# A change to a kernel

A Trainium2 kernel in Tile. Each change is traced through the code before it is run; then its result is given, and at the end why.

## The inputs

From the reference program:

~~~python
D_MODEL = 1024
BATCH = 1
SEQ = 256
DEPTH = 2
CHUNK = 64
Q_BLOCK = 128
N_BRANCH = 3
BRANCH_W = D_MODEL
EPS = 1e-6
FOX_HD = 64
FOX_HEADS = BRANCH_W // FOX_HD
SSM_HD = 64
SSM_HEADS = BRANCH_W // SSM_HD
SSM_W = SSM_HEADS * SSM_HD
SSM_GROUPS = 4
SSM_STATE = 128
SSM_CONV_K = 4
SSM_CONV_DIM = SSM_W + 2 * SSM_GROUPS * SSM_STATE
DIFF_HD = 64
DIFF_HEADS = BRANCH_W // (2 * DIFF_HD)
DIFF_QK_W = DIFF_HEADS * 2 * DIFF_HD
DIFF_V_W = DIFF_HEADS * 2 * DIFF_HD
ROPE_THETA = 500000.0
ROT_DIM = DIFF_HD // 4
SPLIT_SIZES = (
    BRANCH_W, BRANCH_W, BRANCH_W, FOX_HEADS, BRANCH_W,
    SSM_W, SSM_CONV_DIM, SSM_HEADS,
    DIFF_QK_W, DIFF_QK_W, DIFF_V_W, DIFF_V_W,
    N_BRANCH * D_MODEL,
)
N_IN = sum(SPLIT_SIZES)
kernel_name = 'hybrid_fox_ssd_diffattn_streaming'
_drawn_inputs = setup_inputs
def setup_inputs(seed: int = 0) -> dict:
    key = jax.random.key(seed)
    ks = jax.random.split(key, 16)
    f32 = jnp.float32
    x = jax.random.normal(ks[0], (BATCH, SEQ, D_MODEL), f32)
    norm_w = 1.0 + 0.02 * jax.random.normal(ks[1], (DEPTH, D_MODEL), f32)
    w_in = jax.random.normal(ks[2], (DEPTH, D_MODEL, N_IN), f32) * D_MODEL ** -0.5
    b_forget = jax.random.uniform(ks[3], (DEPTH, FOX_HEADS), f32, minval=1.0, maxval=4.0)
    conv_w = jax.random.normal(ks[4], (DEPTH, SSM_CONV_K, SSM_CONV_DIM), f32) * SSM_CONV_K ** -0.5
    conv_b = 0.01 * jax.random.normal(ks[5], (DEPTH, SSM_CONV_DIM), f32)
    dt0 = jnp.exp(jax.random.uniform(ks[6], (DEPTH, SSM_HEADS), f32,
                                     minval=math.log(1e-3), maxval=math.log(1e-1)))
    dt_bias = dt0 + jnp.log(-jnp.expm1(-dt0))
    a_log = jnp.log(jax.random.uniform(ks[7], (DEPTH, SSM_HEADS), f32, minval=1.0, maxval=16.0))
    d_skip = 1.0 + 0.02 * jax.random.normal(ks[8], (DEPTH, SSM_HEADS), f32)
    ssm_norm_w = 1.0 + 0.02 * jax.random.normal(ks[9], (DEPTH, SSM_W), f32)
    diff_lambda = 0.1 * jax.random.normal(ks[10], (DEPTH, 4, DIFF_HD), f32)
    subln_w = 1.0 + 0.02 * jax.random.normal(ks[11], (DEPTH, 2 * DIFF_HD), f32)
    w_branch = jax.random.normal(ks[12], (DEPTH, N_BRANCH, BRANCH_W, D_MODEL), f32) * BRANCH_W ** -0.5
    w_out = jax.random.normal(ks[13], (DEPTH, D_MODEL, D_MODEL), f32) * D_MODEL ** -0.5
    final_norm_w = 1.0 + 0.02 * jax.random.normal(ks[14], (D_MODEL,), f32)
    return {'x': x, 'norm_w': norm_w, 'w_in': w_in, 'b_forget': b_forget, 'conv_w': conv_w,
            'conv_b': conv_b, 'dt_bias': dt_bias, 'a_log': a_log, 'd_skip': d_skip,
            'ssm_norm_w': ssm_norm_w, 'diff_lambda': diff_lambda, 'subln_w': subln_w,
            'w_branch': w_branch, 'w_out': w_out, 'final_norm_w': final_norm_w}
def setup_inputs(seed=0):
    import zlib
    import numpy as np
    out = dict(_drawn_inputs(seed))
    spreads = {}
    factors = {'conv_b': 5.626,
     'd_skip': 6.725,
     'ssm_norm_w': 4.139,
     'diff_lambda': 4.025,
     'subln_w': 8.0,
     'final_norm_w': 2.873}
    for name, (base, spread) in spreads.items():
        noise = np.random.default_rng([zlib.crc32(name.encode()), seed]).standard_normal(out[name].shape)
        drawn = base * np.exp(spread * noise) if base else spread * noise
        out[name] = jnp.asarray(drawn.astype(out[name].dtype))
    for name, factor in factors.items():
        out[name] = (out[name] * factor).astype(out[name].dtype)
    return out
~~~

## The kernel

This version passes the check below.

~~~python
import math
from contextlib import ExitStack
import numpy as np
import concourse.bass as bass
import concourse.tile as tile
from concourse import mybir
from concourse.masks import make_identity
from concourse._compat import with_exitstack
F32 = mybir.dt.float32
F32R = mybir.dt.float32r
AF = mybir.ActivationFunctionType
ALU = mybir.AluOpType
AX = mybir.AxisListType
P = 128
D = 1024
T = 256
DEPTH = 2
EPS = 1e-6
NEG = -1.0e30
BIG = 3.0e38
KT = D // P
UNITS = 4
KU = KT // UNITS
FQ, FK, FV, FF, FG = 0, 1024, 2048, 3072, 3088
SZ, SX, SB, SC, SDT = 4112, 5136, 6160, 6672, 7184
DQ, DK, DV, DG, MG = 7200, 8224, 9248, 10272, 11296
BUDGET = 3.0
URGENT = 3000
WARM = 24
BEHIND = 1
ACTSQ = (2, 4)
def rope_tables():
    pos = np.arange(T, dtype=np.float32)
    inv = np.float32(500000.0) ** (-np.arange(0, 16, 2, dtype=np.float32) / np.float32(16))
    ang = (pos[:, None] * inv[None, :]).astype(np.float32)
    c, s = np.cos(ang).T, np.sin(ang).T
    cos = np.tile(np.concatenate([c, c]), (8, 1))
    sin = np.tile(np.concatenate([-s, s]), (8, 1))
    return np.ascontiguousarray(np.stack([cos, sin], axis=1).astype(np.float32))
def chunk_list():
    names = []
    names += [("fv0", [("w", FV, 512)]), ("fv1", [("w", FV + 512, 272)]),
              ("fv2", [("w", FV + 784, 240), ("w", FF, 16), ("w", SDT, 16)])]
    col = dict(fq0=FQ, fk0=FK, fg0=FG, fq1=FQ + 512, fk1=FK + 512, fg1=FG + 512,
               sB=SB, sC=SC, sx0=SX, sx1=SX + 512, sz0=SZ, sz1=SZ + 512,
               dq0=DQ, dk0=DK, dv0=DV, dv1=DV + 512, dq1=DQ + 512, dk1=DK + 512, dg0=DG, dg1=DG + 512)
    col.update({f"mg{n}{c}": MG + n * D + 512 * c for n in range(3) for c in range(2)})
    order = ["fq0", "fk0", "fg0", "fq1", "fk1", "fg1", "sB", "sC", "sx0", "sx1", "mg00", "mg01", "wb00", "wb01",
             "sz0", "sz1", "dq0", "dk0", "dv0", "dv1", "dq1", "dk1", "dg0", "dg1",
             "mg10", "mg11", "wb10", "wb11", "mg20", "mg21", "wb20", "wb21", "wo0", "wo1"]
    for k in order:
        if k in col:
            names.append((k, [("w", col[k], 512)]))
        elif k[:2] == "wb":
            names.append((k, [("b" + k[2], 512 * int(k[3]), 512)]))
        else:
            names.append((k, [("o", 512 * int(k[2]), 512)]))
    out, off = [], 0
    for l in range(DEPTH):
        for k, parts in names:
            n = sum(p[2] for p in parts)
            out.append((l, k, parts, off, n))
            off += D * n
    return out, off
def pack_weights(w_in, w_branch, w_out):
    chunks, total = chunk_list()
    flat = np.empty(total, w_in.dtype)
    for l, k, parts, off, n in chunks:
        src = []
        for t, c, m in parts:
            a = w_in[l] if t == "w" else w_out[l] if t == "o" else w_branch[l, int(t[1])]
            src.append(a[:, c:c + m])
        a = np.concatenate(src, axis=1) if len(src) > 1 else src[0]
        flat[off:off + D * n] = a.reshape(UNITS, KU, P, n).transpose(0, 2, 1, 3).reshape(-1)
    return flat
def pack_small(conv_w, conv_b, ssm_norm_w, subln_w):
    rows = np.concatenate([conv_w.reshape(DEPTH, 64, P), conv_b.reshape(DEPTH, 16, P),
                           ssm_norm_w.reshape(DEPTH, 8, P), subln_w.reshape(DEPTH, 1, P)], axis=1)
    return np.ascontiguousarray(rows.transpose(0, 2, 1))
@with_exitstack
def trunk(ctx: ExitStack, tc: tile.TileContext, x, norm_w, weights, small, vectors,
          final_norm_w, rope_t, out):
    nc = tc.nc
    V, S, G, PE = nc.vector, nc.scalar, nc.gpsimd, nc.tensor
    const = ctx.enter_context(tc.tile_pool(name="const", bufs=1))
    wraw = ctx.enter_context(tc.tile_pool(name="wraw", bufs=4))
    wsp = ctx.enter_context(tc.tile_pool(name="wsp", bufs=8))
    ap = ctx.enter_context(tc.tile_pool(name="ap", bufs=20))
    sp = ctx.enter_context(tc.tile_pool(name="sp", bufs=5))
    tp = ctx.enter_context(tc.tile_pool(name="tp", bufs=2))
    sm = ctx.enter_context(tc.tile_pool(name="sm", bufs=2))
    dr = ctx.enter_context(tc.tile_pool(name="dr", bufs=1, space=bass.MemoryType.DRAM))
    pp = ctx.enter_context(tc.tile_pool(name="pp", bufs=3, space=bass.MemoryType.PSUM))
    pq = ctx.enter_context(tc.tile_pool(name="pq", bufs=3, space=bass.MemoryType.PSUM))
    pt = ctx.enter_context(tc.tile_pool(name="pt", bufs=2, space=bass.MemoryType.PSUM))
    SMALL = nc.sync
    def a4(shape=None):
        return ap.tile(shape or [P, 4, 256], F32, name="a4")
    def halves():
        return tuple([ap.tile([P, 4, 256], F32R, name="a4") for _ in range(2)] for _ in range(2))
    def at(half, kt):
        return half[kt // 4][:, kt % 4, :]
    def bank(pool, name):
        return pool.tile([P, 512], F32, name=name)
    ident = const.tile([P, P], F32, name="ident")
    upper = const.tile([P, P], F32, name="upper")
    ones = const.tile([P, P], F32, name="ones")
    bmask = const.tile([P, 384], F32, name="bmask")
    mhalf = const.tile([P, 8], F32, name="mhalf")
    rot = const.tile([P, 2, T], F32, name="rot")
    def constants():
        make_identity(nc, ident)
        G.memset(ones, 1.0)
        G.memset(upper, 1.0)
        G.affine_select(out=upper, in_=upper, pattern=[[1, P]], compare_op=ALU.is_ge,
                        fill=0.0, base=0, channel_multiplier=-1)
        G.memset(bmask, 0.0)
        G.memset(bmask[0:64, 64:P], NEG)
        G.memset(bmask[0:64, 320:384], NEG)
        G.memset(mhalf, -0.5)
    par = [dict() for _ in range(DEPTH)]
    def load_params(l):
        d = par[l]
        lam_init = 0.8 - 0.6 * math.exp(-0.3 * l)
        pT = const.tile([P, 89], F32, name=f"pT{l}")
        nc.sync.dma_start(pT, small[l])
        br = const.tile([P, 320], F32, name=f"br{l}")
        nc.sync.dma_start(br, vectors[l].partition_broadcast(P))
        V.tensor_scalar(out=pT[:, 0:80], in0=pT[:, 0:80], scalar1=0.5, scalar2=None, op0=ALU.mult)
        V.tensor_scalar(out=pT[:, 88:89], in0=pT[:, 88:89], scalar1=0.5 * (1.0 - lam_init),
                        scalar2=None, op0=ALU.mult)
        d["conv"] = lambda j, k: pT[:, k * 16 + j:k * 16 + j + 1]
        d["convb"] = lambda j: pT[:, 64 + j:65 + j]
        d["snw"] = lambda j: pT[:, 80 + j:81 + j]
        d["subln"] = pT[:, 88:89]
        d["bias"] = br[:, 0:32]
        S.activation(out=br[:, 32:48], in_=br[:, 32:48], func=AF.Exp)
        d["ea"] = br[:, 32:48]
        d["dskip"] = br[:, 48:64]
        lv = br[:, 64:320].rearrange("p (a d) -> p a d", d=64)
        ls = const.tile([P, 2], F32, name=f"ls{l}")
        V.tensor_tensor(out=lv[:, 0::2, :], in0=lv[:, 0::2, :], in1=lv[:, 1::2, :], op=ALU.mult)
        V.tensor_reduce(out=ls, in_=lv[:, 0::2, :], axis=AX.X, op=ALU.add)
        S.activation(out=ls, in_=ls, func=AF.Exp)
        nlam = const.tile([P, 1], F32, name=f"nlam{l}")
        V.tensor_tensor(out=nlam, in0=ls[:, 1:2], in1=ls[:, 0:1], op=ALU.subtract)
        V.tensor_scalar(out=nlam, in0=nlam, scalar1=-lam_init, scalar2=None, op0=ALU.add)
        d["nlam"] = nlam
    def rstd_of(ss, n, eps, width):
        r = sm.tile([P, 8], F32, name="rstd")
        V.tensor_scalar(out=r[:, 0:width], in0=ss, scalar1=1.0 / n, scalar2=eps,
                        op0=ALU.mult, op1=ALU.add)
        G.tensor_tensor(out=r[:, 0:width], in0=r[:, 0:width], in1=mhalf[:, 0:width], op=ALU.pow)
        return r
    def split_bank(ps, hi, lo, scale=None):
        if scale is None:
            return (S.copy(out=hi, in_=ps),
                    V.tensor_tensor(out=lo, in0=ps, in1=hi.bitcast(F32), op=ALU.subtract))
        else:
            S.activation(out=hi, in_=ps, func=AF.Copy, scale=scale)
            V.scalar_tensor_tensor(out=lo, in0=ps, scalar=scale, in1=hi.bitcast(F32),
                                   op0=ALU.mult, op1=ALU.subtract)
    def split_rows(src, hi, lo, tt, c):
        ps = bank(pt, "pt")
        for j in range(4):
            PE.transpose(ps[:, j * P:(j + 1) * P],
                         src[:, (4 * c + j) * P:(4 * c + j + 1) * P], ident)
        ts = slice(tt * P, (tt + 1) * P)
        return split_bank(ps.rearrange("p (j t) -> p j t", t=P), hi[c][:, :, ts], lo[c][:, :, ts])
    def norm_scale(ss):
        V.tensor_reduce(out=ss[:, 0:1], in_=ss, axis=AX.X, op=ALU.add)
        return rstd_of(ss[:, 0:1], D, EPS, 1)
    def norm_apply(xt, xs, r, wb, c):
        cs = slice(512 * c, 512 * c + 512)
        V.scalar_tensor_tensor(out=xs[:, cs], in0=xt[:, cs], scalar=r[:, 0:1], in1=wb[:, cs],
                               op0=ALU.mult, op1=ALU.mult)
    chunks, _ = chunk_list()
    def load_chunk(off, total, after=None, behind=()):
        units = []
        for u in range(UNITS):
            raw = wraw.tile([P, KU * 512], F32, name="raw")[:, 0:KU * total]
            o = off + u * KU * P * total
            ins = nc.sync.dma_start(raw, weights[o:o + KU * P * total].rearrange("(p f) -> p f", p=P)).ins
            if u == BEHIND:
                for late in behind:
                    tc.add_manual_dep(late, ins.name, mybir.DependencyInfo(
                        mybir.DependencyClass.NoSync, mybir.DependencyReason.DATA), reason="order")
            hi = wsp.tile([P, KU * 512], F32R, name="whi")[:, 0:KU * total]
            lo = wsp.tile([P, KU * 512], F32R, name="wlo")[:, 0:KU * total]
            with ExitStack() as es:
                if u > 0 and after:
                    for ins in after:
                        es.enter_context(tc.issue_after(ins))
                S.copy(out=hi, in_=raw)
                V.tensor_tensor(out=lo, in0=raw, in1=hi.bitcast(F32), op=ALU.subtract)
            units.append(tuple(t.rearrange("p (k n) -> p k n", k=KU) for t in (hi, lo)))
        return units, total
    ORDER = [(u, k, i) for u in range(UNITS) for k in range(KU) for i in range(3)]
    EARLY = [(u, k, i) for u, i in ((0, 0), (0, 1), (0, 2), (1, 0), (1, 2), (1, 1),
                                    (2, 0), (2, 2), (2, 1), (3, 0), (3, 2), (3, 1)) for k in range(KU)]
    def bform(ch, act, tt, order=ORDER):
        units, n = ch
        ahi, alo = act
        ps = bank(pp, "pp")
        for u, k, i in order:
            whi, wlo = units[u]
            kt = u * KU + k
            ts = slice(tt * P, (tt + 1) * P)
            a, w = ((ahi, whi), (ahi, wlo), (alo, whi))[i]
            PE.matmul(ps[:, 0:n], lhsT=at(a, kt)[:, ts], rhs=w[:, k, 0:n],
                      start=((u, k, i) == order[0]), stop=((u, k, i) == order[-1]))
        return ps
    def aform(ch, act, jj):
        units, n = ch
        ahi, alo = act
        ps = bank(pp, "pp")
        for u in range(UNITS):
            whi, wlo = units[u]
            for k in range(KU):
                kt = u * KU + k
                for j in range(2):
                    c0 = (2 * jj + j) * P
                    for i, (w, a) in enumerate(((whi, ahi), (whi, alo), (wlo, ahi))):
                        PE.matmul(ps[:, j * T:(j + 1) * T], lhsT=w[:, k, c0:c0 + P], rhs=at(a, kt),
                                  start=(kt == 0 and j == 0 and i == 0), stop=(kt == KT - 1 and j == 1 and i == 2))
        return ps
    scr_x = dr.tile([2, P, D], F32, name="scr_x")
    L = [dict() for _ in range(DEPTH)]
    def make_h(l, tt, xt, xs, ss, gap):
        st = L[l]
        if tt == 0:
            st["hT"] = halves()
        with tc.high_priority(URGENT):
            r = norm_scale(ss)
            for c in range(2):
                norm_apply(xt, xs, r, st["nwb"], c)
        yield gap
        with tc.high_priority(URGENT):
            for c in range(2):
                st["split"] = split_rows(xs, st["hT"][0], st["hT"][1], tt, c)
        st[f"h{tt}"] = True
    def load_nwb(l):
        wb = a4([P, D])
        nc.sync.dma_start(wb, norm_w[l].partition_broadcast(P))
        L[l]["nwb"] = wb
    jobs = []
    slot = [0]
    def start_job(gen, *args):
        jobs.append([gen(*args), slot[0]])
    def pump(budget):
        slot[0] += 1
        i = 0
        while i < len(jobs):
            gen, ready = jobs[i]
            if ready > slot[0]:
                i += 1
                continue
            if budget <= 0 and not (len(jobs[i]) > 2):
                i += 1
                continue
            try:
                r = next(gen)
            except StopIteration:
                jobs.pop(i)
                continue
            if r == "wait":
                pass
            else:
                gap, cost = r if isinstance(r, tuple) else (r, 0.0)
                jobs[i][1] = slot[0] + gap
                budget -= cost
            i += 1
        return budget
    def need(l, *names):
        while any(k not in L[l] for k in names):
            yield "wait"
    def small_chain(l, ps_by_tt):
        st, pr = L[l], par[l]
        v = sm.tile([P, 2, 32], F32, name="sc_v", bufs=1)
        for tt in range(2):
            V.tensor_tensor(out=v[:, tt, :], in0=ps_by_tt[tt], in1=pr["bias"], op=ALU.add)
        V.tensor_scalar(out=v[:, :, 0:16], in0=v[:, :, 0:16], scalar1=-1.0, scalar2=None, op0=ALU.mult)
        m = sm.tile([P, 2, 32], F32, name="sc_m", bufs=1)
        V.scalar_tensor_tensor(out=m, in0=v, scalar=-1.0, in1=v, op0=ALU.mult, op1=ALU.min)
        S.activation(out=m, in_=m, func=AF.Exp)
        s = sm.tile([P, 2, 32], F32, name="sc_s", bufs=1)
        V.tensor_scalar(out=s, in0=m, scalar1=2.0, scalar2=None, op0=ALU.add)
        V.reciprocal(out=s, in_=s)
        V.tensor_tensor(out=s, in0=s, in1=m, op=ALU.mult)
        q = sm.tile([P, 2, 32], F32, name="sc_q", bufs=1)
        V.tensor_tensor(out=q, in0=s, in1=s, op=ALU.mult)
        p = sm.tile([P, 2, 32], F32, name="sc_p", bufs=1)
        V.tensor_scalar(out=p, in0=q, scalar1=2.0 / 15, scalar2=None, op0=ALU.mult)
        for c in (13, 11, 9, 7, 5, 3):
            V.scalar_tensor_tensor(out=p, in0=p, scalar=2.0 / c, in1=q, op0=ALU.add, op1=ALU.mult)
        V.scalar_tensor_tensor(out=p, in0=p, scalar=2.0, in1=s, op0=ALU.add, op1=ALU.mult)
        lm = sm.tile([P, 2, 32], F32, name="sc_l")
        V.scalar_tensor_tensor(out=lm, in0=v, scalar=0.0, in1=p, op0=ALU.max, op1=ALU.add)
        dt = sm.tile([P, 2, 16], F32, name="sc_dt")
        V.tensor_copy(dt, lm[:, :, 16:32])
        for tt in range(2):
            V.scalar_tensor_tensor(out=lm[:, tt, 16:32], in0=lm[:, tt, 16:32], scalar=-1.0,
                                   in1=pr["ea"], op0=ALU.mult, op1=ALU.mult)
        yield 2, 1.5
        ps = bank(pq, "pq")
        for tt in range(2):
            PE.matmul(ps[:, tt * 16:(tt + 1) * 16], lhsT=upper, rhs=lm[:, tt, 16:32],
                      start=True, stop=True)
        acs = sm.tile([P, 2, 16], F32, name="sc_acs")
        V.tensor_copy(acs, ps[:, 0:32].rearrange("p (t h) -> p t h", h=16))
        pf = bank(pq, "pq")
        PE.matmul(pf[0:32, 0:P], lhsT=lm[:, 0, :], rhs=upper, start=True, stop=True)
        PE.matmul(pf[0:32, P:T], lhsT=lm[:, 1, :], rhs=upper, start=True, stop=False)
        PE.matmul(pf[0:16, P:T], lhsT=lm[:, 0, 0:16], rhs=ones, start=False, stop=True)
        cum = sm.tile([32, T], F32, name="sc_cum", bufs=1)
        V.tensor_copy(cum, pf[0:32, 0:T])
        V.tensor_scalar(out=cum[0:16], in0=cum[0:16], scalar1=8.0, scalar2=None, op0=ALU.mult)
        scr = dr.tile([32, T], F32, name=f"scr{l}")
        SMALL.dma_start(scr, cum)
        st.update(dt=dt, acs=acs, scr=scr)
    SPANS = ((0, slice(0, P)), (1, slice(P, 384)))
    LOH, HIH = slice(0, 64), slice(64, P)
    def stack_q(src, dst):
        for q, main, rest in zip(dst, (LOH, HIH), (HIH, LOH)):
            S.copy(out=q[main], in_=src[main])
            V.tensor_tensor(out=q[rest], in0=src[main], in1=q[main].bitcast(F32), op=ALU.subtract)
    def stack_k(src, dst, klo):
        khi = tp.tile([P, 2, T], F32R, name="khi", bufs=1)
        S.copy(out=khi, in_=src)
        for k, main, rest in zip(dst, (LOH, HIH), (HIH, LOH)):
            S.copy(out=k[main], in_=src[main])
            S.copy(out=k[rest], in_=src[main])
        V.tensor_tensor(out=klo, in0=src, in1=khi.bitcast(F32), op=ALU.subtract)
    def split_qk(key, src, tiles, jj):
        d = [t[:, 2 * jj:2 * jj + 2, :] for t in tiles]
        if key[1] == "q":
            stack_q(src, d)
        else:
            stack_k(src, d[0:2], d[2])
    def f4():
        return ap.tile([P, 4, 256], F32R, name="a4")
    def scores(st, pre, c, j, i, sc, bias, nm, rs):
        q, k, kl = st[f"{pre}q{c}"][i], st[f"{pre}k{c}"][i], st[f"{pre}k{c}"][2]
        r = HIH if i else LOH
        ps = bank(pq, "pq")
        for o, qs, n in ((0, slice(0, P), P), (P, slice(P, T), T)):
            PE.matmul(ps[:, o:o + n], lhsT=q[:, j, qs], rhs=k[:, j, 0:n], start=True, stop=False)
            PE.matmul(ps[:, o:o + n], lhsT=q[r, j, qs], rhs=kl[r, j, 0:n], start=False, stop=True)
        for t, sl in SPANS:
            V.tensor_tensor_reduce(out=sc[:, sl], in0=ps[:, sl], in1=bias[:, sl], scale=-0.125, scalar=BIG,
                                   op0=ALU.add, op1=ALU.min, accum_out=nm[:, t:t + 1])
        for t, sl in SPANS:
            S.activation(out=sc[:, sl], in_=sc[:, sl], func=AF.Exp, scale=-1.0,
                         bias=nm[:, t:t + 1], accum_out=rs[:, t:t + 1])
    def fox(l):
        st = L[l]
        yhi, ylo = halves()
        st["_yA"] = [(yhi, ylo), 0]
        for b in range(8):
            start_job(fox_pair, l, b, yhi, ylo)
    def fox_pair(l, b, yhi, ylo):
        st = L[l]
        c, j = b // 4, b % 4
        yield from need(l, "scr")
        sc = sp.tile([P, 2, 384], F32, name="sc")
        rows = st["scr"][2 * b:2 * b + 2, :]
        SMALL.dma_start(sc[:, :, 0:P], rows[:, 0:P].partition_broadcast(P))
        SMALL.dma_start(sc[:, :, P:384], rows.partition_broadcast(P))
        for i in (0, 2):
            v = sc[:, :, i * P:(i + 1) * P]
            G.affine_select(out=v, in_=v, pattern=[[0, 2], [-1, P]], compare_op=ALU.is_ge,
                            fill=NEG, base=0, channel_multiplier=1)
        yield 1, 0.0
        yield from need(l, f"fq{c}", f"fk{c}")
        nm = sm.tile([P, 2, 2], F32, name="nm")
        rs = sm.tile([P, 2, 2], F32, name="rs")
        for i in range(2):
            scores(st, "f", c, j, i, sc[:, i, :], sc[:, i, :], nm[:, i, :], rs[:, i, :])
        ri = sm.tile([P, 2, 2], F32, name="ri")
        V.reciprocal(out=ri, in_=rs)
        V.tensor_scalar(out=ri, in0=ri, scalar1=0.5, scalar2=None, op0=ALU.mult)
        for i in range(2):
            for t, sl in SPANS:
                V.tensor_scalar(out=sc[:, i, sl], in0=sc[:, i, sl], scalar1=ri[:, i, t:t + 1],
                                scalar2=None, op0=ALU.mult)
        yield 2, 2.2
        yield from need(l, "fv", f"fg{c}")
        pTs = []
        for i in range(2):
            ps = bank(pq, "pq")
            for t in range(3):
                PE.transpose(ps[:, t * P:(t + 1) * P], sc[:, i, t * P:(t + 1) * P], ident)
            pT = tp.tile([P, 384], F32, name="pT", bufs=3)
            S.copy(out=pT, in_=ps[:, 0:384])
            pTs.append(pT)
        yield 1, 0.0
        po = bank(pt, "pt")
        for i in range(2):
            h = 2 * b + i
            r = slice(64 * i, 64 * i + 64)
            v0, v1 = st["fv"]
            PE.matmul(po[r, 0:T], lhsT=v0[:, h * 64:(h + 1) * 64], rhs=pTs[i][:, 0:T],
                      start=True, stop=False)
            PE.matmul(po[r, P:T], lhsT=v1[:, h * 64:(h + 1) * 64], rhs=pTs[i][:, T:384],
                      start=False, stop=True)
        yt = sc[:, 0, 0:T]
        V.tensor_tensor(out=yt, in0=po[:, 0:T], in1=st[f"fg{c}"][:, j, :], op=ALU.mult)
        S.copy(out=at(yhi, b), in_=yt)
        V.tensor_tensor(out=at(ylo, b), in0=yt, in1=at(yhi, b).bitcast(F32), op=ALU.subtract)
        st["_yA"][1] += 1
        if st["_yA"][1] == 8:
            st["yA"] = st["_yA"][0]
        yield 1, 0.75
    def conv_tile(l, u, xc, j):
        pr = par[l]
        S.activation(out=xc, in_=u, func=AF.Identity, scale=pr["conv"](j, 3), bias=pr["convb"](j))
        for k in (2, 1, 0):
            s = 3 - k
            V.scalar_tensor_tensor(out=xc[:, s:T], in0=u[:, 0:T - s], scalar=pr["conv"](j, k),
                                   in1=xc[:, s:T], op0=ALU.mult, op1=ALU.add)
    def ssd(l):
        st = L[l]
        st["_s"] = dict(n=0)
        start_job(ssd_cb, l)
        for c in range(2):
            for tt in range(2):
                start_job(ssd_x, l, c, tt)
        for g in range(4):
            start_job(ssd_group, l, g)
        for tt in range(2):
            start_job(ssd_norm, l, tt)
    def ssd_cb(l):
        st = L[l]
        yield from need(l, "sB", "sC")
        yield 1
        bT, cT = st["sB"], st["sC"]
        cb = []
        for gp in range(2):
            ps = bank(pq, "pq")
            for i in range(2):
                for b in range(2):
                    o = (2 * i + b) * P
                    PE.matmul(ps[:, o:o + P], lhsT=bT[:, 2 * gp + i, b * P:(b + 1) * P],
                              rhs=cT[:, 2 * gp + i, b * P:(b + 1) * P], start=True, stop=True)
            m = sm.tile([P, 4, P], F32, name="cb")
            V.tensor_tensor(out=m, in0=ps.rearrange("p (a b) -> p a b", b=P),
                            in1=upper.unsqueeze(1).broadcast_to([P, 4, P]), op=ALU.mult)
            cb.append(m)
        ps = bank(pt, "pt")
        for g in range(4):
            PE.transpose(ps[:, g * P:(g + 1) * P], bT[:, g, 0:P], ident)
        btok = sm.tile([P, 512], F32, name="btok", bufs=1)
        S.copy(out=btok, in_=ps)
        e1 = sm.tile([P, 16], F32, name="e1")
        S.activation(out=e1, in_=st["acs"][:, 1, :], func=AF.Exp)
        st.update(cb=cb, btok=btok, e1=e1)
        yield 1, 1.2
    def ssd_x(l, c, tt):
        st, pr = L[l], par[l]
        yield from need(l, f"sx{c}", "dt")
        yield 1
        xc = st[f"sx{c}"]
        if c == 0:
            st[f"xdt{tt}"] = a4([P, D])
            st[f"ys{tt}"] = a4([P, D])
        xdt, y = st[f"xdt{tt}"], st[f"ys{tt}"]
        ps = bank(pt, "pt")
        for j in range(4):
            PE.transpose(ps[:, j * P:(j + 1) * P], xc[:, j, tt * P:(tt + 1) * P], ident)
        p3 = ps.rearrange("p (h d) -> p h d", d=64)
        hs = slice(8 * c, 8 * c + 8)
        o3 = lambda t: t[:, 512 * c:512 * c + 512].rearrange("p (h d) -> p h d", d=64)
        V.tensor_tensor(out=o3(xdt), in0=p3,
                        in1=st["dt"][:, tt, hs].unsqueeze(2).broadcast_to([P, 8, 64]), op=ALU.mult)
        V.tensor_tensor(out=o3(y), in0=p3,
                        in1=pr["dskip"][:, hs].unsqueeze(2).broadcast_to([P, 8, 64]), op=ALU.mult)
        st[f"x{c}{tt}"] = True
        yield 1, 1.2
    def ssd_group(l, g):
        st = L[l]
        c = g // 2
        yield from need(l, "acs", "cb", f"x{c}0", f"x{c}1")
        acs = st["acs"]
        dc = a4()
        SMALL.dma_start(dc, st["scr"][16 + 4 * g:20 + 4 * g, :].partition_broadcast(P))
        yield 1
        if g == 0:
            st["xdd"] = a4([P, D])
            st["st0"] = a4([P, D])
        xdd, st0 = st["xdd"], st["st0"]
        xdt = [st["xdt0"], st["xdt1"]]
        y = [st["ys0"], st["ys1"]]
        ds = sm.tile([P, 4], F32, name="ds")
        V.tensor_tensor(out=ds, in0=dc[:, :, P - 1], in1=acs[:, 0, 4 * g:4 * g + 4], op=ALU.subtract)
        S.activation(out=ds, in_=ds, func=AF.Exp)
        gs = slice(256 * g, 256 * g + 256)
        for i in range(4):
            for b in range(2):
                bs = slice(b * P, (b + 1) * P)
                V.tensor_scalar(out=dc[:, i, bs], in0=dc[:, i, bs],
                                scalar1=acs[:, b, 4 * g + i:4 * g + i + 1], scalar2=0.0,
                                op0=ALU.subtract, op1=ALU.min)
        S.activation(out=dc, in_=dc, func=AF.Exp)
        V.tensor_tensor(out=xdd[:, gs].rearrange("p (h d) -> p h d", d=64),
                        in0=xdt[0][:, gs].rearrange("p (h d) -> p h d", d=64),
                        in1=ds.unsqueeze(2).broadcast_to([P, 4, 64]), op=ALU.mult)
        V.tensor_tensor(out=dc, in0=dc,
                        in1=st["cb"][c][:, 2 * (g % 2):2 * (g % 2) + 2, :].rearrange("p b k -> p (b k)")
                        .unsqueeze(1).broadcast_to([P, 4, 256]), op=ALU.mult)
        yield 2, 3.2
        ps = bank(pt, "pt")
        PE.matmul(ps[:, 0:256], lhsT=st["btok"][:, g * P:(g + 1) * P], rhs=xdd[:, gs], start=True, stop=True)
        S.copy(out=st0[:, gs], in_=ps[:, 0:256])
        ps = bank(pq, "pq")
        for b in range(2):
            for i in range(4):
                h = 4 * g + i
                PE.matmul(ps[:, b * 256 + i * 64:b * 256 + (i + 1) * 64],
                          lhsT=dc[:, i, b * P:(b + 1) * P], rhs=xdt[b][:, h * 64:(h + 1) * 64],
                          start=True, stop=True)
        for b in range(2):
            V.tensor_tensor(out=y[b][:, gs], in0=y[b][:, gs], in1=ps[:, b * 256:(b + 1) * 256], op=ALU.add)
        yield 1, 0.7
        ps = bank(pq, "pq")
        PE.matmul(ps[:, 0:256], lhsT=st["sC"][:, g, P:T], rhs=st0[:, gs], start=True, stop=True)
        tmp = xdd[:, gs]
        V.tensor_tensor(out=tmp.rearrange("p (h d) -> p h d", d=64),
                        in0=ps[:, 0:256].rearrange("p (h d) -> p h d", d=64),
                        in1=st["e1"][:, 4 * g:4 * g + 4].unsqueeze(2).broadcast_to([P, 4, 64]), op=ALU.mult)
        V.tensor_tensor(out=y[1][:, gs], in0=y[1][:, gs], in1=tmp, op=ALU.add)
        st["_s"]["n"] += 1
        if st["_s"]["n"] == 4:
            st["ysd"] = True
        yield 1, 0.7
    def ssd_norm(l, tt):
        st = L[l]
        yield from need(l, "ysd", f"sz{tt}")
        y = st[f"ys{tt}"]
        V.tensor_tensor(out=y, in0=y, in1=st[f"sz{tt}"], op=ALU.mult)
        ss = sm.tile([P, 4], F32, name="ss4")
        for g in range(4):
            gs = slice(256 * g, 256 * g + 256)
            S.activation(out=st["xdt0"][:, gs], in_=y[:, gs], func=AF.Square, accum_out=ss[:, g:g + 1])
        r = rstd_of(ss, 256, 4.0 * EPS, 4)
        yield 1, 1.2
        for g in range(4):
            gs = slice(256 * g, 256 * g + 256)
            V.tensor_scalar(out=y[:, gs], in0=y[:, gs], scalar1=r[:, g:g + 1], scalar2=None, op0=ALU.mult)
        yield 1, 0.8
        if tt == 1:
            start_job(transposed, l, "yB", [st["ys0"], st["ys1"]], lambda j: par[l]["snw"](j))
    def transposed(l, name, y, scale):
        yield 1
        yhi, ylo = halves()
        for j2 in range(4):
            ps = bank(pt, "pt")
            for i in range(2):
                j = 2 * j2 + i
                for tt in range(2):
                    PE.transpose(ps[:, i * T + tt * P:i * T + (tt + 1) * P], y[tt][:, j * P:(j + 1) * P], ident)
            for i in range(2):
                j = 2 * j2 + i
                split_bank(ps[:, i * T:(i + 1) * T], at(yhi, j), at(ylo, j), scale(j))
            if j2 == 3:
                L[l][name] = (yhi, ylo)
            if j2 % 2:
                yield (1, 1.6)
    swap = [i ^ 8 for i in range(32)]
    def rope(l, c):
        st = L[l]
        q, k = st[f"_dq{c}"], st[f"_dk{c}"]
        rp = tp.tile([P, 2, T], F32, name="rp", bufs=1)
        views = []
        for hp_ in range(2):
            for t, src in enumerate((q, k)):
                for m in range(2):
                    b0 = 64 * hp_ + 32 * t + 16 * m
                    views.append((rp[b0:b0 + 16], src[64 * m:64 * m + 16, 2 * hp_:2 * hp_ + 2, :]))
        for d_, s_ in views:
            SMALL.dma_start(d_, s_)
        yield 1
        sw = tp.tile([P, 2, T], F32, name="sw")
        V.stream_shuffle(out=sw, in_=rp, mask=swap)
        V.tensor_tensor(out=sw, in0=sw, in1=rot[:, 1, :].unsqueeze(1).broadcast_to([P, 2, T]), op=ALU.mult)
        V.tensor_tensor(out=rp, in0=rp, in1=rot[:, 0, :].unsqueeze(1).broadcast_to([P, 2, T]), op=ALU.mult)
        V.tensor_tensor(out=rp, in0=rp, in1=sw, op=ALU.add)
        for d_, s_ in views:
            SMALL.dma_start(s_, d_)
        yield 1, 2.4
        for key, src in ((f"dq{c}", q), (f"dk{c}", k)):
            tiles = [f4() for _ in range(2 if key[1] == "q" else 3)]
            for jj in range(2):
                split_qk(key, src[:, 2 * jj:2 * jj + 2, :], tiles, jj)
            st[key] = tiles
            yield 1, 1.2 if key[1] == "k" else 2.4
    def diff(l):
        L[l]["_d"] = 0
        for h in range(8):
            start_job(diff_head, l, h)
    def diff_head(l, h):
        st, pr = L[l], par[l]
        c, j = h // 4, h % 4
        yield from need(l, f"dq{c}", f"dk{c}")
        sc = sp.tile([P, 2, 384], F32, name="sc")
        nm = sm.tile([P, 2, 2], F32, name="dnm")
        rs = sm.tile([P, 2, 2], F32, name="drs")
        for i in range(2):
            scores(st, "d", c, j, i, sc[:, i, :], bmask, nm[:, i, :], rs[:, i, :])
        ri = sm.tile([P, 2, 2], F32, name="dri")
        V.reciprocal(out=ri, in_=rs)
        V.tensor_scalar(out=ri[:, 1, :], in0=ri[:, 1, :], scalar1=pr["nlam"], scalar2=None, op0=ALU.mult)
        for t, sl in SPANS:
            V.tensor_scalar(out=sc[:, 1, sl], in0=sc[:, 1, sl], scalar1=ri[:, 1, t:t + 1], scalar2=None,
                            op0=ALU.mult)
            V.scalar_tensor_tensor(out=sc[:, 0, sl], in0=sc[:, 0, sl], scalar=ri[:, 0, t:t + 1],
                                   in1=sc[:, 1, sl], op0=ALU.mult, op1=ALU.add)
        yield 2, 2.3
        yield from need(l, "dv", "dg")
        if "yd0" not in st:
            st["yd0"], st["yd1"] = a4([P, D]), a4([P, D])
        ps = bank(pq, "pq")
        for t in range(3):
            PE.transpose(ps[:, t * P:(t + 1) * P], sc[:, 0, t * P:(t + 1) * P], ident)
        pT = tp.tile([P, 384], F32, name="pT", bufs=3)
        S.copy(out=pT, in_=ps[:, 0:384])
        yield 1, 0.0
        v0, v1 = st["dv"]
        po = bank(pt, "pt")
        hs = slice(h * P, (h + 1) * P)
        PE.matmul(po[:, 0:P], lhsT=pT[:, 0:P], rhs=v0[:, hs], start=True, stop=True)
        PE.matmul(po[:, P:T], lhsT=pT[:, P:T], rhs=v0[:, hs], start=True, stop=False)
        PE.matmul(po[:, P:T], lhsT=pT[:, T:384], rhs=v1[:, hs], start=False, stop=True)
        ss = sm.tile([P, 2], F32, name="ss2")
        junk = sc[:, 1, 0:P]
        for tt in range(2):
            S.activation(out=junk, in_=po[:, tt * P:(tt + 1) * P], func=AF.Square, accum_out=ss[:, tt:tt + 1])
        r = rstd_of(ss, P, EPS, 2)
        for tt in range(2):
            V.scalar_tensor_tensor(out=st[f"yd{tt}"][:, hs], in0=po[:, tt * P:(tt + 1) * P],
                                   scalar=r[:, tt:tt + 1], in1=st["dg"][tt][:, hs],
                                   op0=ALU.mult, op1=ALU.mult)
        st["_d"] += 1
        yield 1, 0.5
        if st["_d"] == 8 and "_dt" not in st:
            st["_dt"] = True
            start_job(transposed, l, "yC", [st["yd0"], st["yd1"]], lambda j: pr["subln"])
    def plan(l):
        st = L[l]
        items = []
        def put(t, c0, ps, n):
            S.copy(out=t[:, c0:c0 + n], in_=ps[:, 0:n])
        def two(key):
            if key not in st:
                st[key] = [a4([P, D]) for _ in range(2)]
            return st[key]
        def v_evac(key, c0, n, last, extra=None):
            def f(tt, ps):
                put(two("_" + key)[tt], c0, ps, n)
                if extra:
                    extra(tt, ps)
                if last and tt == 1:
                    st[key] = st["_" + key]
            return f
        def fv_small(tt, ps):
            st.setdefault("_sm", {})[tt] = ps
            if tt == 1:
                start_job(small_chain, l, [st["_sm"][t][:, 240:272] for t in range(2)])
        def gate_evac(key, c0, last):
            def f(tt, ps):
                t = two("_" + key)[tt][:, c0:c0 + 512]
                S.activation(out=t, in_=ps, func=AF.Tanh, scale=0.5)
                V.scalar_tensor_tensor(out=t, in0=t, scalar=1.0, in1=ps, op0=ALU.add, op1=ALU.mult)
                if last and tt == 1:
                    st[key] = st["_" + key]
                    for i in range(2):
                        st[f"{key}{i}"] = st[key][i]
            return f
        def mg_evac(nb, c):
            def f(jj, ps):
                if jj == 0:
                    st[f"mg{nb}{c}"] = a4()
                S.activation(out=st[f"mg{nb}{c}"][:, 2 * jj:2 * jj + 2, :],
                             in_=ps.rearrange("p (a t) -> p a t", t=T), func=AF.Tanh, scale=0.5)
            return f
        def t_evac(key):
            def f(jj, ps):
                if jj == 0:
                    st["_" + key] = [f4() for _ in range(2 if key[1] == "q" else 3)]
                split_qk(key, ps.rearrange("p (a t) -> p a t", t=T), st["_" + key], jj)
                if jj == 1:
                    st[key] = st["_" + key]
            return f
        def r_evac(key):
            def f(jj, ps):
                if jj == 0:
                    st["_" + key] = a4()
                S.copy(out=st["_" + key][:, 2 * jj:2 * jj + 2, :], in_=ps.rearrange("p (a t) -> p a t", t=T))
                if jj == 1 and key[:2] == "dk":
                    start_job(rope, l, int(key[2]))
            return f
        def g_evac(key):
            def f(jj, ps):
                if jj == 0:
                    st["_" + key] = a4()
                t = st["_" + key][:, 2 * jj:2 * jj + 2, :]
                p3 = ps.rearrange("p (a t) -> p a t", t=T)
                S.activation(out=t, in_=p3, func=AF.Tanh, scale=0.5)
                V.scalar_tensor_tensor(out=t, in0=t, scalar=1.0, in1=p3, op0=ALU.add, op1=ALU.mult)
                if jj == 1:
                    st[key] = st["_" + key]
            return f
        def c_evac(key, j0):
            def f(jj, ps):
                if jj == 0:
                    st["_" + key] = a4()
                t = st["_" + key]
                u = tp.tile([P, 2, T], F32, name="sw")
                S.copy(out=u, in_=ps.rearrange("p (a t) -> p a t", t=T))
                for i in range(2):
                    conv_tile(l, u[:, i, :], t[:, 2 * jj + i, :], j0 + 2 * jj + i)
                sl = t[:, 2 * jj:2 * jj + 2, :]
                S.activation(out=u, in_=sl, func=AF.Tanh)
                V.scalar_tensor_tensor(out=sl, in0=u, scalar=1.0, in1=sl, op0=ALU.add, op1=ALU.mult)
                if jj == 1:
                    st[key] = t
            return f
        def wb_evac(nb, c):
            def f(jj, ps):
                js = slice(2 * jj, 2 * jj + 2)
                p3 = ps.rearrange("p (a t) -> p a t", t=T)
                t = st[f"mg{nb}{c}"][:, js, :]
                if nb == 0 and jj == 0:
                    st[f"m{c}"] = st[f"mg{nb}{c}"]
                m = st[f"m{c}"][:, js, :]
                V.scalar_tensor_tensor(out=t, in0=t, scalar=1.0, in1=p3, op0=ALU.add, op1=ALU.mult)
                if nb > 0:
                    V.tensor_tensor(out=m, in0=m, in1=t, op=ALU.add)
                if nb == 2:
                    if jj == 0 and c == 0:
                        st["mT"] = halves()
                    hi, lo = (z[c][:, js, :] for z in st["mT"])
                    S.copy(out=hi, in_=m)
                    V.tensor_tensor(out=lo, in0=m, in1=hi.bitcast(F32), op=ALU.subtract)
            return f
        def wo_evac(c):
            def f(tt, ps):
                cs = slice(512 * c, 512 * c + 512)
                xr = st["xres"][tt]
                if c == 0:
                    st[f"xs{tt}"] = (a4([P, D]), sm.tile([P, 4], F32, name="ss"))
                xs, ss = st[f"xs{tt}"]
                last = l + 1 == DEPTH
                with tc.high_priority(URGENT):
                    for q in range(2):
                        qs = slice(512 * c + 256 * q, 512 * c + 256 * q + 256)
                        V.scalar_tensor_tensor(out=xr[:, qs], in0=ps[:, 256 * q:256 * q + 256], scalar=0.5,
                                               in1=xr[:, qs], op0=ALU.mult, op1=ALU.add)
                        S.activation(out=xs[:, qs], in_=xr[:, qs], func=AF.Square,
                                     accum_out=ss[:, 2 * c + q:2 * c + q + 1])
                if c == 1 and not last:
                    SMALL.dma_start(scr_x[tt], xr)
                    start_job(make_h, l + 1, tt, xr, xs, ss, 1)
                if c == 1 and last:
                    with tc.high_priority(URGENT):
                        xw = a4([P, D])[:, 0:512]
                        V.tensor_tensor(out=xw, in0=xr[:, cs], in1=st["fw"][:, cs], op=ALU.mult)
                        r = norm_scale(ss)
                        S.activation(out=xs[:, cs], in_=xw, func=AF.Copy, scale=r[:, 0:1])
                        norm_apply(xr, xs, r, st["fw"], 0)
                        for cc in range(2):
                            oc = slice(512 * cc, 512 * cc + 512)
                            nc.sync.dma_start(out[0, tt * P:(tt + 1) * P, oc], xs[:, oc])
            return f
        def start(gen):
            return lambda: gen(l)
        def h():
            return st["hT"]
        def A(key, ev, pre=None, act=h, wait=None):
            items.append(dict(kind="A", n=1, act=act, evac=[ev], pre=pre, wait=wait, l=l, key=key))
        def B(key, evs, act=h, pre=None, wait=None):
            items.append(dict(kind="B", n=len(evs), act=act, evac=evs, pre=pre, wait=wait, l=l, key=key))
        B("fv0", [v_evac("fv", 0, 512, False), v_evac("fv", 512, 272, False)])
        B("fv2", [v_evac("fv", 784, 240, True, fv_small)])
        A("fq0", t_evac("fq0"), pre=start(fox))
        A("fk0", t_evac("fk0"))
        A("fg0", g_evac("fg0"))
        A("fq1", t_evac("fq1"))
        A("fk1", t_evac("fk1"))
        A("fg1", g_evac("fg1"))
        A("sB", c_evac("sB", 8), pre=start(ssd))
        A("sC", c_evac("sC", 12))
        A("sx0", c_evac("sx0", 0))
        A("sx1", c_evac("sx1", 4))
        def mgroup(nb):
            for c in range(2):
                A(f"mg{nb}{c}", mg_evac(nb, c))
        def wgroup(nb, key):
            for c in range(2):
                A(f"wb{nb}{c}", wb_evac(nb, c), act=lambda: st[key], wait=key)
        mgroup(0)
        wgroup(0, "yA")
        for c in range(2):
            B(f"sz{c}", [gate_evac("sz", 512 * c, c == 1)])
        A("dq0", r_evac("dq0"), pre=start(diff))
        A("dk0", r_evac("dk0"))
        for c in range(2):
            B(f"dv{c}", [v_evac("dv", 512 * c, 512, c == 1)])
        A("dq1", r_evac("dq1"))
        A("dk1", r_evac("dk1"))
        for c in range(2):
            B(f"dg{c}", [gate_evac("dg", 512 * c, c == 1)])
        mgroup(1)
        wgroup(1, "yB")
        mgroup(2)
        def load_res():
            st["xres"] = [a4([P, D]) for _ in range(2)]
            for tt in range(2):
                src = x[0, tt * P:(tt + 1) * P, :] if l == 0 else scr_x[tt]
                nc.sync.dma_start(st["xres"][tt], src)
            if l + 1 < DEPTH:
                load_nwb(l + 1)
            else:
                st["fw"] = a4([P, D])
                nc.sync.dma_start(st["fw"], final_norm_w.partition_broadcast(P))
        for c in range(2):
            A(f"wb2{c}", wb_evac(2, c), act=lambda: st["yC"], wait="yC", pre=load_res if c else None)
        B("wo0", [wo_evac(0), wo_evac(1)], act=lambda: st["mT"])
        return items
    items = plan(0) + plan(1)
    queue = list(chunks)
    loaded = []
    def prefetch(n, after=None, behind=()):
        while queue and n > 0:
            l_, k_, _, off, m = queue.pop(0)
            loaded.append((l_, k_, load_chunk(off, m, after, behind)))
            n -= 1
    constants()
    xt = [a4([P, D]) for _ in range(2)]
    def load_x(tt):
        for c in range(2):
            cs = slice(512 * c, 512 * c + 512)
            yield nc.sync.dma_start(xt[tt][:, cs], x[0, tt * P:(tt + 1) * P, cs]).ins
    warm = bank(pq, "pq")
    for i in range(WARM):
        PE.transpose(warm[:, (i % 4) * P:(i % 4 + 1) * P], ident, ident)
    list(load_x(0))
    load_nwb(0)
    x1 = list(load_x(1))
    for tt in range(2):
        xs, ss = a4([P, D]), sm.tile([P, 4], F32, name="ss")
        with tc.high_priority(URGENT):
            for q in range(4):
                qs = slice(256 * q, 256 * q + 256)
                if q < ACTSQ[tt]:
                    S.activation(out=xs[:, qs], in_=xt[tt][:, qs], func=AF.Square, accum_out=ss[:, q:q + 1])
                else:
                    V.tensor_tensor_reduce(out=xs[:, qs], in0=xt[tt][:, qs], in1=xt[tt][:, qs], scale=1.0,
                                           scalar=0.0, op0=ALU.mult, op1=ALU.add, accum_out=ss[:, q:q + 1])
        g = make_h(0, tt, xt[tt], xs, ss, 1)
        next(g)
        if tt == 0:
            for _ in g:
                pass
            prefetch(1, [i.ins for i in L[0]["split"]], x1)
            prefetch(1)
        else:
            jobs.append([g, 1])
    for idx, it in enumerate(items):
        if it["key"] == "dq0" and it["l"] == 0:
            with tc.issue_after(L[0]["split"][0].ins), tc.issue_after(L[0]["split"][1].ins):
                load_params(1)
            nc.sync.dma_start(rot, rope_t)
        if it["pre"]:
            it["pre"]()
        l = it["l"]
        if it["wait"]:
            n = 0
            while it["wait"] not in L[l]:
                assert jobs
                pump(100.0)
                n += 1
            if n > 1:
                print("forced", l, it["key"], n)
        prefetch(it["n"])
        got = [loaded.pop(0) for _ in range(it["n"])]
        assert got[0][:2] == (l, it["key"]), (got[0][:2], it["key"])
        if idx == 0:
            ch, act = got[0][2], it["act"]()
            it["evac"][0](0, bform(ch, act, 0, EARLY))
            while "h1" not in L[0]:
                pump(BUDGET)
            it["evac"][0](1, bform(ch, act, 1))
            pump(BUDGET)
            got, it["evac"] = got[1:], it["evac"][1:]
            with tc.issue_after(L[0]["split"][0].ins), tc.issue_after(L[0]["split"][1].ins):
                load_params(0)
        for s in range(2):
            for (_, _, ch), ev in zip(got, it["evac"]):
                if it["kind"] == "A":
                    ev(s, aform(ch, it["act"](), s))
                else:
                    if "h1" not in L[l] and s == 1:
                        pump(0.0)
                        assert "h1" in L[l]
                    ev(s, bform(ch, it["act"](), s))
                pump(BUDGET)
    while jobs:
        pump(100.0)
def kernel(x, norm_w, w_in, b_forget, conv_w, conv_b, dt_bias, a_log, d_skip, ssm_norm_w, diff_lambda,
           subln_w, w_branch, w_out, final_norm_w):
    import concourse.bacc as bacc
    from concourse.bass_utils import run_bass_kernel_spmd
    g = np.ascontiguousarray
    vectors = np.concatenate([b_forget, dt_bias, a_log, d_skip, np.reshape(diff_lambda, (DEPTH, 256))], axis=1)
    named = [("x", x), ("norm_w", norm_w),
             ("weights", pack_weights(np.asarray(w_in), np.asarray(w_branch), np.asarray(w_out))),
             ("small", pack_small(*(np.asarray(a) for a in (conv_w, conv_b, ssm_norm_w, subln_w)))),
             ("vectors", vectors), ("final_norm_w", final_norm_w), ("rope", rope_tables())]
    nc = bacc.Bacc("TRN2", target_bir_lowering=False, num_devices=1)
    arrays, args = {}, []
    for name, a in named:
        a = g(a)
        arrays[f"in_{name}_dram"] = a
        args.append(nc.dram_tensor(f"in_{name}_dram", a.shape, mybir.dt.from_np(a.dtype),
                                   kind="ExternalInput").ap())
    args.append(nc.dram_tensor("out_0_dram", (1, T, D), F32, kind="ExternalOutput").ap())
    with tile.TileContext(nc, schedule_with_timeline_sim=True) as tc:
        trunk(tc, *args)
    r = run_bass_kernel_spmd(nc, [arrays], core_ids=[0])
    return r.results[0]["out_0_dram"]
~~~

## The check

Each version is built for the chip and then run in the instruction-level simulator with its race detector on. The run must end, and the outputs must be finite and agree with the reference within bounds. A version can fail by a data race, a semaphore race, a deadlock, NaN or inf, wrong values, a read of memory that it has not written, or a refusal by the build. The simulator fills memory that was never written with NaN and refuses most reads of bytes that still belong to an earlier tile. Tile gives a tile its slot at its first write; tiles of one tag take their slots in the order in which the code first writes them, while other ready work may be reordered; a deadlock over slots is found when the kernel is built.

## Change 1, to the kernel above

~~~diff
--- before.py
+++ after.py
@@ -45,7 +45,7 @@
                sB=SB, sC=SC, sx0=SX, sx1=SX + 512, sz0=SZ, sz1=SZ + 512,
                dq0=DQ, dk0=DK, dv0=DV, dv1=DV + 512, dq1=DQ + 512, dk1=DK + 512, dg0=DG, dg1=DG + 512)
     col.update({f"mg{n}{c}": MG + n * D + 512 * c for n in range(3) for c in range(2)})
-    order = ["fq0", "fk0", "fg0", "fq1", "fk1", "fg1", "sB", "sC", "sx0", "sx1", "mg00", "mg01", "wb00", "wb01",
+    order = ["fq0", "fk0", "fg0", "sB", "sC", "fq1", "fk1", "fg1", "sx0", "sx1", "mg00", "mg01", "wb00", "wb01",
              "sz0", "sz1", "dq0", "dk0", "dv0", "dv1", "dq1", "dk1", "dg0", "dg1",
              "mg10", "mg11", "wb10", "wb11", "mg20", "mg21", "wb20", "wb21", "wo0", "wo1"]
     for k in order:
@@ -324,28 +324,26 @@
         for q, main, rest in zip(dst, (LOH, HIH), (HIH, LOH)):
             S.copy(out=q[main], in_=src[main])
             V.tensor_tensor(out=q[rest], in0=src[main], in1=q[main].bitcast(F32), op=ALU.subtract)
-    def stack_k(src, dst, klo):
-        khi = tp.tile([P, 2, T], F32R, name="khi", bufs=1)
-        S.copy(out=khi, in_=src)
-        for k, main, rest in zip(dst, (LOH, HIH), (HIH, LOH)):
+    def stack_k(src, dst, dlo):
+        for k, kl, main, rest in zip(dst, dlo, (LOH, HIH), (HIH, LOH)):
             S.copy(out=k[main], in_=src[main])
+            V.tensor_tensor(out=kl[main], in0=src[main], in1=k[main].bitcast(F32), op=ALU.subtract)
             S.copy(out=k[rest], in_=src[main])
-        V.tensor_tensor(out=klo, in0=src, in1=khi.bitcast(F32), op=ALU.subtract)
+            S.copy(out=kl[rest], in_=kl[main].bitcast(F32))
     def split_qk(key, src, tiles, jj):
         d = [t[:, 2 * jj:2 * jj + 2, :] for t in tiles]
         if key[1] == "q":
             stack_q(src, d)
         else:
-            stack_k(src, d[0:2], d[2])
+            stack_k(src, d[0:2], d[2:4])
     def f4():
         return ap.tile([P, 4, 256], F32R, name="a4")
     def scores(st, pre, c, j, i, sc, bias, nm, rs):
-        q, k, kl = st[f"{pre}q{c}"][i], st[f"{pre}k{c}"][i], st[f"{pre}k{c}"][2]
-        r = HIH if i else LOH
+        q, k, kl = st[f"{pre}q{c}"][i], st[f"{pre}k{c}"][i], st[f"{pre}k{c}"][2 + i]
         ps = bank(pq, "pq")
         for o, qs, n in ((0, slice(0, P), P), (P, slice(P, T), T)):
             PE.matmul(ps[:, o:o + n], lhsT=q[:, j, qs], rhs=k[:, j, 0:n], start=True, stop=False)
-            PE.matmul(ps[:, o:o + n], lhsT=q[r, j, qs], rhs=kl[r, j, 0:n], start=False, stop=True)
+            PE.matmul(ps[:, o:o + n], lhsT=q[:, j, qs], rhs=kl[:, j, 0:n], start=False, stop=True)
         for t, sl in SPANS:
             V.tensor_tensor_reduce(out=sc[:, sl], in0=ps[:, sl], in1=bias[:, sl], scale=-0.125, scalar=BIG,
                                    op0=ALU.add, op1=ALU.min, accum_out=nm[:, t:t + 1])
@@ -588,7 +586,7 @@
             SMALL.dma_start(s_, d_)
         yield 1, 2.4
         for key, src in ((f"dq{c}", q), (f"dk{c}", k)):
-            tiles = [f4() for _ in range(2 if key[1] == "q" else 3)]
+            tiles = [f4() for _ in range(2 if key[1] == "q" else 4)]
             for jj in range(2):
                 split_qk(key, src[:, 2 * jj:2 * jj + 2, :], tiles, jj)
             st[key] = tiles
@@ -685,7 +683,7 @@
         def t_evac(key):
             def f(jj, ps):
                 if jj == 0:
-                    st["_" + key] = [f4() for _ in range(2 if key[1] == "q" else 3)]
+                    st["_" + key] = [f4() for _ in range(2 if key[1] == "q" else 4)]
                 split_qk(key, ps.rearrange("p (a t) -> p a t", t=T), st["_" + key], jj)
                 if jj == 1:
                     st[key] = st["_" + key]
@@ -784,11 +782,11 @@
         A("fq0", t_evac("fq0"), pre=start(fox))
         A("fk0", t_evac("fk0"))
         A("fg0", g_evac("fg0"))
+        A("sB", c_evac("sB", 8), pre=start(ssd))
+        A("sC", c_evac("sC", 12))
         A("fq1", t_evac("fq1"))
         A("fk1", t_evac("fk1"))
         A("fg1", g_evac("fg1"))
-        A("sB", c_evac("sB", 8), pre=start(ssd))
-        A("sC", c_evac("sC", 12))
         A("sx0", c_evac("sx0", 0))
         A("sx1", c_evac("sx1", 4))
         def mgroup(nb):
~~~

### Trace

1. The hunks in order.
- `chunk_list`: `sB`, `sC` move ahead of `fq1`, `fk1`, `fg1`; the offsets in `weights` shift.
- `stack_k`: `khi` (pool `tp`) goes; two `kl` tiles replace one; new `S.copy(out=kl[rest], in_=kl[main].bitcast(F32))`.
- `split_qk`: passes `d[2:4]`.
- `scores`: `kl` is index `2 + i`; the second matmul contracts over 128 partitions instead of 64, in the same `pq` bank.
- `rope` and `t_evac`: a key set takes 4 tiles of tag `a4` (pool `ap`, `bufs=20`) instead of 3.
- `plan`: the same reordering, and `start(ssd)` runs three items earlier.

2. Do the two orders agree? Both read fq0, fk0, fg0, sB, sC, fq1, fk1, fg1, sx0, sx1. `pack_weights` and `queue` both come from `chunk_list()`, so `assert got[0][:2] == (l, it["key"])` holds.

3. Values. For head i, `q[main]` holds hi and `q[rest]` holds lo. `k` holds hi on both halves, so matmul one gives (qhi+qlo)·khi. Now `kl[main]` = src − hi, copied to `kl[rest]`, so matmul two gives (qhi+qlo)·klo: the old term plus qlo·klo, which is more exact. For i=0 `kl[0:64]` is written, then `kl[64:128]`; for i=1 the reverse. Trip jj writes columns 2jj:2jj+2, so j=0..3 are filled before `st[key]` is set.

4. Legality. The new subtract reads `src[main]` and `k[main]`, which start on one partition, whether `src` is PSUM (`t_evac`) or SBUF (`rope`). The new copy is ScalarE, SBUF to SBUF, across halves, with an F32R output. The removed `khi` carried only its own slot wait. The matmul pair keeps `start=True` then `start=False` on the same columns, and the first group is closed before the second `start=True`.

5. The early `ssd` jobs. `ssd_cb` needs only `sB`, `sC` but reads `st["acs"]`. `small_chain` starts at fv2, tt=1, yields 2, and sets `acs` about two pumps later, during fq0; sC ends five items after that, so the key exists.

6. Does tag `a4` fit through the FoX phase? Tiles live in layer 0, by first write: hT 4, fv 2, fq0 2, fk0 4, fg0 1 = 13. `xt`, `xs`, `nwb` are dead after the second split, the one that sets `h1`. `fox` calls `halves()`, but those tiles get slots at their first write: `yhi[0]`, `ylo[0]` at the end of pair 0, `yhi[1]`, `ylo[1]` at pair 4.

7. Pump timing, with s0 the pump after fq0 jj=0 (two pumps per item): fk0 s2–3, fg0 s4–5, sB s6–7, sC s8–9, fq1 s10–11, fk1 s12–13, fg1 s14–15, sx0 s16–17.
- `fk0` is set before s3. Pair 0 scores at s3 and costs 2.2, leaving 0.8 > 0, so pair 1 also scores; the budget is then negative.
- s4: pairs 2 and 3 score.
- s5: `fg0` is set; pairs 0 and 1 transpose at cost 0.
- s6: pairs 0 and 1 finish (0.75 each); pairs 2 and 3 transpose.
- s7: pairs 2 and 3 finish.
All reads of fq0 and fk0 are traced by s4, and those of fg0 by s7. Peak: at most 13 + sB + 2 yA = 16. After s7, seven tiles fall away: hT 4, fv 2, yA 2, sB 1 = 9.

8. Second half. sC makes 10, fq1 12, fk1 16, fg1 17, with sB still counted. Pairs 4, 5 score at s13 and pairs 6, 7 at s14, which frees six tiles: 11. Then yA's other two, sx0, sx1 give 15, and fv and fg1 die at s17: 12. The `ssd_x` jobs add xdt0, ys0, xdt1, ys1, and the groups add `dc`, xdd, st0. With mg00 and mg01 that is hT 4, yA 4, sB, sC, sx 2, 4, xdd, st0, mg 2 = 20 at the very worst, but sB dies at `ssd_cb` and sx0 and sx1 at `ssd_x`, giving 17 plus up to three `dc`. No key set is live here, so the extra tile plays no part.

9. Tag `sc` (`bufs=5`): eight pairs write it once `scr` exists. Pairs 5–7 issue a DMA on `nc.sync` into a slot that pairs 0–2 release at s6–7. Those releases need chunks fk0 and fg0, whose loads are traced earlier and are other ready work, free to be scheduled first. Pairs 0–2 keep their position in the new order, so this wait resolves at the same point. `cb` (`bufs=2`) holds exactly two tiles until the groups, and `btok` one.

10. The differential phase is where the fourth tile meets a full pool. Let t0 be the pump after dq0 jj=0: dk0 t2–3, dv0 t4–5, dv1 t6–7, dq1 t8–9, dk1 t10–11, dg0 t12–13, dg1 t14–15.
- Long-lived: hT 4 and m0, m1 (mg00, mg01) 2 = 6. yA died at wb01.
- `sz` is set just before dq0. `ssd_norm` runs in about three pumps, then `transposed` writes yB (4 tiles) around t2–t5 and frees ys0, ys1. sz and xdt0 die at t−1 or t0. yB lives until wb11: base 10.
- `rope(0)` starts at dk0 jj=1: DMAs at t3, rotation at t4, q split at t5, k split at t6. Live at t6: base 10, dv 2, dq0 2, `_dk0` 1, dk0 4 = 19. ys0 and ys1 are read out by then, and `_dq0` died at t5.
- After t6 `_dk0` dies: 18. Heads 0–3 score two per pump (2.3 each) at about t7 and t8. `_dq1` at t8 makes 19, then dq0 and dk0 go: 13.

11. Does t5 or t6 exceed 20 if yB is late? At t5: hT 4, m 2, dv 2, `_dq0`, `_dk0`, dq0 2 = 12, plus yB 4 and ys 2 = 18. `transposed` stands ahead of `rope` in `jobs` and takes budget first, so ys is freed before the k split. Even with ys alive, t6 would be 21 only if its last transposes were traced after the split; those transposes need only yB slots. The count stays at 19.

12. `rope(1)`: `_dq1`, `_dk1` give 14 on base 10 + dv 2. dg adds 2 at t12–13: 16. The q split at t13 adds 2 and frees `_dq1`: 17. The k split at t14 adds 4: hT 4, m 2, yB 4, dv 2, dg 2, dq1 2, `_dk1` 1, dk1 4 = 21. With three key tiles the same sum is 20, exactly `bufs=20`, which agrees with the passing code.

13. Can anything release a slot at 21? `stack_k` writes k0, kl0, k1, kl1 in order, so kl1 is the 21st tile, first written in trip jj=0.
- `_dk1` is read by kl1's own subtract, so it cannot die first.
- dq1 and dk1 wait for heads 4–7; the i=1 scores need kl1. dq1[0], k0 and kl0 are freed by the i=0 scores of all four heads, which need four `sc` slots. Heads 0–3 hold four of five until they finish, and finishing needs `yd0`, `yd1`, two more `a4` tiles written after kl1.
- dv and dg are read by all eight heads.
- hT is read by mg10..mg21 and yB by wb10, wb11; their evacuations need `mg` tiles of tag `a4`, first written after kl1, and the `pp` banks stay held until then.
- m0, m1 live to wb2.
Could dg come later? dg0 is traced at t12–13, before the split at t14, so both dg tiles take slots first. Every releaser needs kl1 itself or an `a4` slot that comes after kl1: a cycle.

14. Weighing. Order, values and operand legality close in steps 2–5, and the FoX phase peaks at 17 at most. The fault is the 21st live `a4` tile at the dk1 split of layer 0, independent of the schedule as long as the pump timing of step 12 is right. The expected result is a slot deadlock reported when the kernel is built.

Verdict before the run: it deadlocks (chance of passing: 12 in 100).

### Result

The version deadlocked.

~~~text
DeadlockException: Deadlock detected!
Tile a4_4284 (needed by I-4290, InstTensorTensor from kernel.py::330) is waiting for a slot of tag 'a4' (without tag= or offset=, a tile's tag is its name) of pool 'ap' (bufs=20); all of that tag's slots are held by a4_144, a4_145, a4_146, a4_147, a4_2504, a4_2675, a4_3460, a4_3461, a4_3462, a4_3463, a4_3608, a4_3609, a4_4066, a4_4176, a4_4177, a4_4220, a4_4221, a4_4281, a4_4282, a4_4283.
Tile pt_4509 (needed by I-4510, InstMatmult from kernel.py::628) is waiting for a slot of tag 'pt' (without tag= or offset=, a tile's tag is its name) of pool 'pt' (bufs=2); all of that tag's slots are held by pt_4485, pt_4497.
Tile pq_4545 (needed by I-4546, InstMatmult from kernel.py::345) is waiting for a slot of tag 'pq' (without tag= or offset=, a tile's tag is its name) of pool 'pq' (bufs=3); all of that tag's slots are held by pq_4366, pq_4394, pq_4536.
Tile dnm_4534 (needed by I-4541, InstCustomDveAnt from kernel.py::348) is waiting for a slot of tag 'dnm' (without tag= or offset=, a tile's tag is its name) of pool 'sm' (bufs=2); all of that tag's slots are held by dnm_4355, dnm_4383.
Tile whi_4653 (needed by I-4655, InstTensorCopy from kernel.py::194) is waiting for a slot of tag 'whi' (without tag= or offset=, a tile's tag is its name) of pool 'wsp' (bufs=8); all of that tag's slots are held by whi_4232, whi_4238, whi_4244, whi_4250, whi_4412, whi_4418, whi_4424, whi_4430.
Tile raw_4824 (needed by I-4825, InstDMACopy from kernel.py::183) is waiting for a slot of tag 'raw' (without tag= or offset=, a tile's tag is its name) of pool 'wraw' (bufs=4); all of that tag's slots are held by raw_4651, raw_4657, raw_4663, raw_4669.
Tile pp_4756 (needed by I-4757, InstMatmult from kernel.py::224) is waiting for a slot of tag 'pp' (without tag= or offset=, a tile's tag is its name) of pool 'pp' (bufs=3); all of that tag's slots are held by pp_4434, pp_4561, pp_4675.
[cut]
~~~

## Trying a fix

Steps 12 and 13 found it: `a4_4284` is kl1, written by I-4290 in `stack_k` and refused by `ap` (`bufs=20`). The four-tile key set in `rope` needs a 21st slot. Here capacity grows by one, paid for with the freed `khi` and a shared `rp` slot.

~~~diff
--- before.py
+++ after.py
@@ -86,5 +86,5 @@
     wraw = ctx.enter_context(tc.tile_pool(name="wraw", bufs=4))
     wsp = ctx.enter_context(tc.tile_pool(name="wsp", bufs=8))
-    ap = ctx.enter_context(tc.tile_pool(name="ap", bufs=20))
+    ap = ctx.enter_context(tc.tile_pool(name="ap", bufs=21))
     sp = ctx.enter_context(tc.tile_pool(name="sp", bufs=5))
     tp = ctx.enter_context(tc.tile_pool(name="tp", bufs=2))
@@ -568,5 +568,5 @@
         st = L[l]
         q, k = st[f"_dq{c}"], st[f"_dk{c}"]
-        rp = tp.tile([P, 2, T], F32, name="rp", bufs=1)
+        rp = tp.tile([P, 2, T], F32, name="sw")
         views = []
         for hp_ in range(2):
~~~

With 21 slots kl1 gets one, and the slack behind it equals the passing kernel's with three key tiles. The added 4096 bytes per partition match `khi` and the old `rp`, 2048 each, so SBUF stays at the passing total. `rp` and `sw` fill the two slots of one tag, and no convolution falls between them. Layer 1, where the new order meets tiles left over from layer 0, is the remaining risk. Chance of passing: 86 in 100.

The patched version passed the check.

The run confirms that 21 slots of `a4` suffice in both layers and that the build accepts the layout; the patched version was not run on a chip. The patch cures the fault and keeps the whole change. It gives up `rp`'s own buffer: `rp` and `sw` now use both slots of one tag, so `rope` may wait for a slot there. No run tested the `ap` hunk without the `rp` hunk, so the necessity of the `rp` hunk is not shown by a run.

## Why change 1 failed

The rule comes from the check's text: a tile takes its slot at its first write, so a tag deadlocks when each release waits, directly or through others, on a tile that has none. Before the change, the three-tile key set filled the pool exactly; the end of that split then freed `_dk1`, since no fourth tile stood in front of that release.

On a chip. The build stops while the instructions are being ordered, so no program exists and nothing reaches a chip.

The trace in hindsight. Step 12 decided it; its count matches the holders in the message plus the waiting tile.

Step 13 is false in "Heads 0–3 hold four of five until they finish, and finishing needs `yd0`, `yd1`": the last access to `sc` is the Square into `junk`, which comes before the `yd` writes. The two held `dnm` tiles, likely of heads 4 and 5, show that an `sc` slot came free. Head 6 likely stops on `dnm` (`bufs=2`), held by heads that need the second `kl`. The cycle stands all the same.

Step 5's "five items after" is four: fk0, fg0, sB, sC.

Step 9 guessed at scheduling; the passing run of the patched version, which keeps the new order, shows that the FoX phase clears. The message settles step 14's doubt on pump timing.

To carry over. When a change adds a tile to a shared tag, list the live tiles at each first write of that tag, from the new tile's own to the last one made while it is live, and compare with `bufs`. If the count exceeds it, check whether any holder can be released without the waiting tile or a later tile of the same tag.
